# A change to a kernel

A Trainium2 kernel in raw Bass. Each change is traced through the code before it is run; then its result is given, and at the end why.

## The inputs

From the reference program:

~~~python
D_MODEL = 1024
BATCH = 1
SEQ = 256
DEPTH = 1
SB_WIDTH = D_MODEL // 2
SB_HEAD_DIM = 64
SB_HEADS = SB_WIDTH // SB_HEAD_DIM
SB_BLOCK = 128
HGRN_WIDTH = D_MODEL // 2
HGRN_HEAD_DIM = 128
HGRN_HEADS = HGRN_WIDTH // HGRN_HEAD_DIM
HGRN_CHUNK = 64
N_EXPERTS = 32
TOP_K = 4
D_FF = D_MODEL
SWIGLU_ALPHA = 1.702
SWIGLU_LIMIT = 7.0
EXPERT_BLOCK = 128
DEEPNORM_ALPHA = (2 * DEPTH) ** 0.25
DEEPNORM_BETA = (8 * DEPTH) ** -0.25
LN_EPS = 1e-5
RMS_EPS = 1e-6
IN_SPLITS = (SB_WIDTH, SB_WIDTH, SB_WIDTH, HGRN_WIDTH, HGRN_WIDTH, HGRN_WIDTH, HGRN_WIDTH, D_MODEL, D_MODEL)
IN_WIDTH = sum(IN_SPLITS)
D_CONV = D_MODEL
CONV_A_WIDTH = 3
EXPAND = 2
D_INNER = EXPAND * D_MODEL
HEAD_DIM = 64
N_HEADS = D_INNER // HEAD_DIM
N_GROUPS = 4
D_STATE = 128
SSD_CONV_WIDTH = 4
CHUNK = 128
D_XBC = D_INNER + 2 * N_GROUPS * D_STATE
D_FF_2 = 2816
FFN_CONV_WIDTH = 3
N_IN = 2 * D_MODEL + 3 * D_CONV + D_INNER + D_XBC + N_HEADS
EPS = 1e-5
DT_MIN = 1e-3
DT_MAX = 1e-1
def setup_inputs(seed=0):
    out = dict(first_inputs(seed))
    for name, value in second_inputs(seed + 1).items():
        if name != "x":
            out[name + "_2"] = value
    return out
def setup_inputs(seed=0):
    import zlib
    import numpy as np
    out = dict(_drawn_inputs(seed))
    spreads = {}
    factors = {'hgrn_lb_logits': 8.0,
     'hgrn_norm_g': 4.742,
     'router_b': 4.801,
     'expert_b_up': 8.0,
     'expert_b_down': 8.0,
     'ssd_conv_b_2': 4.252,
     'd_skip_2': 8.0,
     'ssd_norm_w_2': 5.812,
     'norm_ffn_w_2': 4.445,
     'ffn_conv_b_2': 6.36,
     'final_norm_w_2': 2.781}
    for name, (base, spread) in spreads.items():
        noise = np.random.default_rng([zlib.crc32(name.encode()), seed]).standard_normal(out[name].shape)
        drawn = base * np.exp(spread * noise) if base else spread * noise
        out[name] = __import__('jax').numpy.asarray(drawn.astype(out[name].dtype))
    for name, factor in factors.items():
        out[name] = (out[name] * factor).astype(out[name].dtype)
    return out
~~~

## The kernel

This version passes the check below. Parts that the changes do not touch are left out, as marked.

~~~python
from collections import namedtuple
from contextlib import ExitStack
import numpy as np
import concourse.bass as bass
from concourse import mybir
from concourse.alu_op_type import AluOpType as ALU
FP32 = mybir.dt.float32
F32R = mybir.dt.float32r
INT32 = mybir.dt.int32
ACT = mybir.ActivationFunctionType
LOG_EXP = "natural_log_exp_and_others"
AX = mybir.AxisListType
P = 128
T = 256
TT = T // P
D = 1024
KD = D // P
COLS = 256
# ... lines 19 to 32 left out
SHARED = ["identity", "strict_upper", "causal", "strict_lower", "ones", "mean512", "stack_iota"]
MIXER1 = ["neg_tri", "neg_diag", "neg_ones", "mean128"] + [f"level{h}" for h in HALVES]
def shape_constants():
    a, b = np.arange(P)[:, None], np.arange(P)[None, :]
    c = {
        "identity": a == b,
# ... lines 39 to 57 left out
        self.eng, self.sem, self.n = eng, sem, 0
# ... lines 59 to 64 left out
class Stream:
# ... lines 66 to 82 left out
    def lo(self, dve, q, s, size):
# ... lines 84 to 89 left out
class FrontStream:
# ... lines 91 to 110 left out
    def lo(self, dve, n):
# ... lines 112 to 121 left out
def features_out(pe, bank, w, x, j, kt, first=True, last=True, wait_k=None):
# ... lines 123 to 142 left out
class LayerNorm:
    def __init__(self, dve, own, h, stats, mv, var_ready, rstd_ready, g, b, h_ready):
        self.dve, self.own, self.h, self.stats, self.mv = dve, own, h, stats, mv
        self.var_ready, self.rstd_ready, self.g, self.b, self.h_ready = var_ready, rstd_ready, g, b, h_ready
# ... lines 147 to 159 left out
    def scale(self, t):
        self.own.wait()
        self.dve.wait_ge(self.rstd_ready, t + 1)
        self.dve.scalar_tensor_tensor(out=self.h[:, t, :], in0=self.h[:, t, :], scalar=self.mv[:, t, 3:4], in1=self.b,
                                      op0=ALU.mult, op1=ALU.add).then_inc(self.h_ready, 1)
def inverse_root(act, own, dst, tmp, src, scale, bias, signal):
    own.add(act.activation(tmp, src, ACT.Ln, scale=scale, bias=bias))
    own.wait()
    act.activation(dst, tmp, ACT.Exp, scale=-0.5).then_inc(signal, 1)
def mixer1(nc, A, s, out_dbg=None):
    with ExitStack() as ctx:
        def sb(name, shape, dt=FP32):
            return ctx.enter_context(nc.sbuf_tensor(name, shape, dt))
        sems = []
        def sem(name):
            sems.append(nc.alloc_semaphore(name))
            return sems[-1]
# ... lines 177 to 201 left out
        def C(name):
            return s.con[:, SHARED.index(name), :] if name in SHARED else con1[:, MIXER1.index(name), :]
# ... lines 204 to 239 left out
        var_ready, ln_rstd, h_ready, ht_mm, ht_out, lg_mm = (sem(n) for n in (
            "var_ready", "ln_rstd", "h_ready", "ht_mm", "ht_out", "lg_mm"))
# ... lines 242 to 257 left out
        s.alpha_identity, s.gate_t, s.g_ready, s.first_h_ready = alpha_identity, gate_t, g_ready, h_ready
# ... lines 259 to 261 left out
        def split_lo(dve, n):
            if n < N_UNITS:
                st.lo(dve, n)
        def load_slot(sp, n, src, kt, cols):
            st.load(sp, n, src, kt, cols, gemms_after[n - st.SLOTS] if n >= st.SLOTS else None)
        def sync(sp):
# ... lines 268 to 328 left out
            sp.wait_ge(h_ready, 2)
# ... lines 330 to 456 left out
        def vector(dve):
# ... lines 458 to 466 left out
            dve.tensor_scalar(alpha_identity[:, :], C("identity"), DEEPNORM_ALPHA, None, op0=ALU.mult).then_inc(alpha_ready, 1)
# ... lines 468 to 478 left out
            diag = lambda name: C(name).unsqueeze(1).unsqueeze(1).to_broadcast([P, 4, 2, P])
# ... lines 480 to 498 left out
            dve.tensor_copy(s.rows[0:16, 0, :].rearrange("p (a c) -> p a c", a=2),
                            s.dskip[0:16, :].unsqueeze(2).to_broadcast([16, 2, 64])).then_inc(rows_zero, 1)
# ... lines 501 to 543 left out
            def exponent_args(j):
                if j == 0:
                    last = hb[:, :, P - 1:P].to_broadcast([P, 4, P])
                    dve.tensor_tensor(E4[:, :, 0:P], last, hb[:, :, 0:P], ALU.subtract).then_inc(e_args, 1)
                    dve.tensor_copy(E4[:, :, P:T], hb[:, :, P:T]).then_inc(e_args, 1)
                else:
                    h = HALVES[j - 1]
                    (b0, b1), (e0, e1) = halves(b_f, h), halves(E, h)
                    ref = b0[:, :, h - 1:h].to_broadcast([P, 512 // h, h])
# ... lines 553 to 559 left out
            for j in range(10):
# ... lines 561 to 582 left out
                if 2 <= j:
                    m = j - 1
                    name = f"level{HALVES[m - 1]}" if m < 8 else "identity"
                    mask = C(name).unsqueeze(1).to_broadcast([P, 4, P])
                    places_of = C(name).bitcast(INT32).unsqueeze(1).unsqueeze(1).to_broadcast([P, 2, 2, P])
                    dve.wait_ge(lv_mm, m + 1)
                    for c in range(2):
                        src = s.bank[(2 if m % 2 else 4) + c][:, :].rearrange("p (b t) -> p b t", b=4)
                        if m == 1:
                            for hh in range(2):
                                ins = dve.tensor_tensor(score[:, 2 * c + hh, 0:3:2, :], src[:, 2 * hh:2 * hh + 2, :], mask[:, 0:2, :], ALU.mult)
                                if hh:
# ... lines 595 to 631 left out
            norm = LayerNorm(dve, own, s.h, stats, mv, var_ready, ln_rstd, ln_g, ln_b, h_ready)
# ... lines 633 to 713 left out
        def tensor(pe):
            pe.wait_ge(identity_loaded, 16)
            for t in range(TT):
                pe.wait_ge(x_loaded[t], 16)
                for k in range(KD):
                    c, i = k // 2, 2 * (k % 2) + t
                    m = pe.transpose(s.bank[2 + c][:, P * i:P * i + P], s.h[:, t, k * P:k * P + P], C("identity"))
# ... lines 721 to 733 left out
            def z_products(g):
                pe.wait_ge(evacuated[0], 2)
                pe.wait_ge(evacuated[1], 2)
                for hh in range(4):
                    h = 4 * g + hh
                    r = slice(64 * (h % 2), 64 * (h % 2) + 64)
                    if g:
                        pe.wait_ge(w_sum, hh + 1)
                    pe.matmul(s.bank[2 + hh][:, 0:256], lhsT=k_t[r, h // 2, 0:P], rhs=q_t[r, h // 2, :], start=True, stop=True)
                    pe.matmul(s.bank[2 + hh][:, 256:384], lhsT=k_t[r, h // 2, P:T], rhs=q_t[r, h // 2, P:T], start=True, stop=True).then_inc(z_mm, 1)
            def tri_products(g):
# ... lines 745 to 749 left out
                for hh in range(4):
                    bank = s.bank[2 + hh]
                    pe.matmul(bank[:, 0:128], lhsT=C("neg_tri"), rhs=spl[:, hh, 0, :], start=True, stop=True)
                    pe.matmul(bank[:, 128:256], lhsT=C("neg_tri"), rhs=spl[:, hh, 1, :], start=True, stop=False)
                    pe.matmul(bank[:, 128:256], lhsT=C("neg_ones"), rhs=spl[:, hh, 2, :], start=False, stop=True)
                    pe.matmul(bank[:, 256:384], lhsT=C("neg_tri"), rhs=spl[:, hh, 2, :], start=True, stop=True).then_inc(tri_mm, 1)
            def pv(g):
# ... lines 757 to 761 left out
                for hh in range(4):
                    h = 4 * g + hh
                    r, c = slice(64 * (h % 2), 64 * (h % 2) + 64), T * (hh // 2)
                    v = v_tok[:, :, 64 * h:64 * h + 64]
                    w = z[:, hh, :, :].rearrange("p b t -> p (b t)")
# ... lines 767 to 769 left out
            def first_gemm():
                hi, lo = st.w(0, KD, COLS)
                for t in range(TT):
                    c, out = slice(t * P, t * P + P), s.bank[0][:, T * t:T * t + T]
                    for w, x in ((hi, x_hi), (hi, x_lo), (lo, x_hi)):
                        for k in range(KD):
# ... lines 776 to 781 left out
                            if t == 0 and w is lo and k % 4 == 0:
                                pe.wait_ge((first_lo, st.lo_done)[k // 4], 1)
                            m = pe.matmul(out, lhsT=w[:, k, c], rhs=x[:, k, :], start=(w is hi and x is x_hi and k == 0), stop=(w is lo and k == KD - 1))
# ... lines 785 to 793 left out
            for i in range(3):
                pe.transpose(s.bank[6][:, P * i:P * i + P], s.rows[:, i, :], C("identity")).then_inc(tr_done, 1)
# ... lines 796 to 806 left out
            def router_bias_rows():
# ... lines 808 to 810 left out
                for k in range(KD):
                    m = pe.matmul(s.bank[6][:, 0:N_EXPERTS], lhsT=s.col("ln1_b", k).to_broadcast([P, P]), rhs=rw[:, k, :], start=(k == 0), stop=(k == KD - 1))
# ... lines 813 to 868 left out
            for gk in range(4):
                m = pe.transpose(s.bank[4][:, P * gk:P * gk + P], s.bias_rows[:, gk:512:4], C("identity"))
# ... lines 871 to 891 left out
            def keep_clock(n, bank):
                for i in range(n):
                    pe.matmul(s.bank[bank][:, 0:256], lhsT=C("identity"), rhs=s.con[:, 1:3, :].rearrange("p n c -> p (n c)"), start=True, stop=True)
            def turned_rows(t):
                pe.wait_ge(centred, t + 1)
                for c in range(2 * t, 2 * t + 2):
                    for i in range(4):
                        k = 4 * (c % 2) + i
                        m = pe.transpose(s.bank[HT_BANK[c]][:, P * i:P * i + P], s.h[:, t, k * P:k * P + P], C("identity"))
# ... lines 901 to 913 left out
            pe.wait_ge(h_ready, 1)
# ... lines 915 to 924 left out
            pe.wait_ge(h_ready, 2)
            s.residual_row(pe, 1, 0)
        return Programs(sync, gpsimd, scalar, vector, tensor), sems
def experts(nc, A, s):
    UNITS = EXPERT_UNITS
    DVE_STEPS = 5 + 2 * 2
    with ExitStack() as ctx:
        def sb(name, shape, dt=FP32):
            return ctx.enter_context(nc.sbuf_tensor(name, shape, dt))
        sems = []
        def sem(name):
            sems.append(nc.alloc_semaphore(name))
            return sems[-1]
# ... lines 938 to 962 left out
        h_ready = s.h_ready
        C = lambda name: s.con[:, SHARED.index(name), :]
# ... lines 965 to 1055 left out
        def vector_steps(dve, steps):
# ... lines 1057 to 1060 left out
            def scaled_one_hot(t):
                return dve.tensor_scalar(scaled[:, t, :, :], iota.unsqueeze(1).to_broadcast([P, 2, SLOTS]), step_cols[:, 1, t:t + 1],
# ... lines 1063 to 1081 left out
            def step(i, last=False):
                base = i * DVE_STEPS
                one_hots(i, base, last)
                dve.wait_ge(bias_now_ready, i + 1)
                for b in range(2):
                    both = pre[:, b, :, :, :]
                    dve.wait_ge(turned, i * 2 + b + 1)
                    dve.tensor_tensor(both.rearrange("p g k n -> p (g k) n").rearrange("p a (h n) -> p a h n", h=2),
                                      TB[b][:, :].rearrange("p (a h n) -> p a h n", a=4, h=2),
                                      bias_now[:, :, 2 * b:2 * b + 2].unsqueeze(3).to_broadcast([P, 4, 2, SLOTS]), ALU.add).then_inc(bank_t_read, 1)
                    dve.wait_ge(bank_t_read, i * 2 + b + 1)
                    glu, lin = pre[:, b, :, 0, :], pre[:, b, :, 1, :]
                    dve.tensor_scalar(glu, glu, 7.0, None, op0=ALU.min).then_inc(glu_ready, 1)
                    dve.tensor_scalar(lin, lin, 7.0, -7.0, op0=ALU.min, op1=ALU.max).then_inc(dve_own, 1)
                for b in range(2):
                    glu, lin = pre[:, b, :, 0, :], pre[:, b, :, 1, :]
                    g = tanh[:, b, :, :]
                    dve.wait_ge(tanh_ready, i * 2 + b + 1)
                    dve.scalar_tensor_tensor(out=g, in0=g, scalar=1.0, in1=glu, op0=ALU.add, op1=ALU.mult).then_inc(dve_own, 1)
                    dve.wait_ge(dve_own, base + (3 if last else 5) + 2 + b + 1)
                    dve.scalar_tensor_tensor(out=act_t[:, b, :, :, :].rearrange("p g h n -> p g (h n)"), in0=lin, scalar=1.0, in1=g,
                                             op0=ALU.add, op1=ALU.mult).then_inc(act_ready, 1)
                if not last:
                    bias_copy(i + 1).then_inc(bias_now_ready, 1)
# ... lines 1106 to 1117 left out
        def vector(dve):
            vector_steps(dve, None)
            own = Count(dve, ln_own)
            norm = LayerNorm(dve, own, s.h, stats, mv, var_ready, ln_rstd, ln_gb[:, 0, :], ln_gb[:, 1, :], h_ready)
# ... lines 1122 to 1130 left out
        def tensor_steps(pe, first):
# ... lines 1132 to 1145 left out
            def turn_gather(i):
                pe.wait_ge(rows_out, i)
                for q in range(4):
                    first = 256 * (q // 2) + q % 2
                    m = pe.transpose(TB[0][:, P * q:P * q + P], g_rows[:, first:256 * (q // 2) + 256:2], C("identity"))
                m.then_inc(gather_turned, 1)
            def turn_scatter():
                for t in range(TT):
                    m = pe.transpose(TB[1][:, P * t:P * t + P], scaled[:, t, :, :].rearrange("p a n -> p (a n)"), C("identity"))
# ... lines 1155 to 1176 left out
            def turn(b):
                for gk in range(4):
                    m = pe.transpose(TB[b][:, P * gk:P * gk + P], up_rows[:, b, gk:512:4], C("identity"))
# ... lines 1180 to 1188 left out
            def turn_gates():
                pe.wait_ge(s.g_ready, 2)
                for t in range(TT):
                    m = pe.transpose(U[1][0:N_EXPERTS, P * t:P * t + P], s.gate[:, t, :], C("identity"))
# ... lines 1193 to 1257 left out
                    step(0, r)
            else:
                n = n_steps(pe)
                early, last = early_round(pe), last_round(pe)
                with pe.Fori(1, early) as q:
                    for r in range(ROUND):
                        step(q, r)
                for r in range(ROUND):
                    step(early, r, False, 1)
                for r in range(ROUND):
                    step(last, r, r == ROUND - 1, 2)
                pe.wait_ge(y_out, n + 1)
                pe.wait_ge(scatter_out, n)
                for t in range(TT):
                    scatter_rows(t).then_inc(scattered, 1)
        def first_tensor(pe):
            tensor_steps(pe, True)
        def tensor(pe):
            tensor_steps(pe, False)
        return Programs(first_sync, first_gpsimd, first_scalar, first_vector, first_tensor), Programs(sync, gpsimd, scalar, vector, tensor)
def mixer2(nc, A, s):
    XBC_TAPS, A_TAPS, N_HEADS, N_GROUPS = 4, 3, 32, 4
    with ExitStack() as ctx:
        def sb(name, shape, dt=FP32):
            return ctx.enter_context(nc.sbuf_tensor(name, shape, dt))
        sems = []
        def sem(name):
            sems.append(nc.alloc_semaphore(name))
            return sems[-1]
        u_hi, u_lo = sb("u_hi", [P, KD, T], F32R), sb("u_lo", [P, KD, T], F32R)
        ya_hi, ya_lo = sb("ya_hi", [P, KD, T], F32R), sb("ya_lo", [P, KD, T], F32R)
        bcv = sb("b_c_v", [P, 24, T])
        xbc = sb("x_b_c", [P, 24, T])
        with nc.sbuf_tensor("w_dt_hi", [P, KD, N_HEADS], F32R) as w_dt_hi, nc.sbuf_tensor("w_dt_lo", [P, KD, N_HEADS], F32R) as w_dt_lo:
            pass
        zt = sb("z", [P, 16, T])
        dt_heads = zt[0:N_HEADS, 8, :]
        gates = sb("gates_2", [P, 16, T])
        x_tok = bcv[:, 8:24, :].rearrange("p a t -> p (a t)").rearrange("p (t f) -> p t f", t=TT)
        decay = bcv[:, 0:6, :].rearrange("p a t -> p (a t)").rearrange("p (r h b) -> p r h b", r=2, h=2)
        squares = [bcv[:, 6:8, :].rearrange("p a t -> p (a t)"), sb("squares", [P, 2 * T])[:, :]]
        cbm = xbc[:, 16:22, :].rearrange("p a t -> p (a t)").rearrange("p (g n) -> p g n", g=4)
        mv = sb("rms_mv", [P, TT, 3])
        w_dt, dt_bias, a_col = sb("w_dt", [P, KD, N_HEADS]), sb("dt_bias", [P, N_HEADS]), sb("a_log", [P, N_HEADS])
# ... lines 1302 to 1309 stand in the diff
        diag = rstd
        diag = diag[:, :].rearrange("p (t c) -> p t c", t=TT)
        squares_of_h = zt[:, 4:8, :].rearrange("p a t -> p (a t)")
        st = s.back
        evac_sem = [sem(f"m3_evac{i}") for i in range(4)]
        (par_loaded, half_ready, r_ready, diag_ready, ut_mm, ut_hi, ut_lo, dt_mm, dt_raw, dt_ready, acum_mm,
         shift_ready, act_own, dve_own, pool_own) = (sem("m3_" + n) for n in (
            "par_loaded", "half_ready", "r_ready", "diag_ready", "ut_mm", "ut_hi", "ut_lo", "dt_mm", "dt_raw", "dt_ready",
            "acum_mm", "shift_ready", "act_own", "dve_own", "pool_own"))
        tap_done, xbc_ready, cv_ready, conv_a, ya_ready, ya_hi_done, ya_done = (sem("m3_" + n) for n in (
            "tap_done", "xbc_ready", "cv_ready", "conv_a", "ya_ready", "ya_hi_done", "ya_done"))
        (cb_mm, cbm_ready, xt_mm, xtok_ready, row_mm, decay_ready, m_ready, y_mm, y_ready, z_tanh, gated, squared,
         ms_mm, rstd_ready, normed, y_hi, y_done) = (sem("m3_" + n) for n in (
# ... lines 1323 to 1329 stand in the diff
        cols = [2048 + COLS * c for c in range(12)] + [7168 + COLS * c for c in range(12)] + [COLS * c for c in range(4)]
        W_IN = {n: c for n, c in zip(range(28), cols)}
        W_IN.update({32 + c: 5120 + COLS * c for c in range(8)})
        W_IN.update({40 + c: 1024 + COLS * c for c in range(4)})
        S_OUT = [(c, kh) for kh in range(2) for c in range(4)]
        O_OUT = [(c, kh) for c in range(2) for kh in range(2)]
        N_UNITS = 56
        bank_seq = [(n, n % 3) for n in range(44)]
        bank_seq += [(48 + c, c) for c in range(4)]
        bank_of, use_of = {}, {}
        seen = [0, 0, 0, 0]
        for n, b in bank_seq:
            bank_of[n], use_of[n] = b, seen[b]
            seen[b] += 1
        for n in range(44, 48):
            bank_of[n], use_of[n] = bank_of[n + 4], use_of[n + 4]
        def split_hi(act, n):
            st.hi(act, n // 3, n % 3, KD * COLS, n - 2 if n >= 3 else None)
        def split_lo(dve, n):
            st.lo(dve, n // 3, n % 3, KD * COLS)
        def pair(t, c):
            return t[:, 2 * c:2 * c + 2, :].rearrange("p a t -> p (a t)")
        def load_step_widths(sp):
            sp.dma_start(w_dt[:, :, :], A["w_in_2"][0].rearrange("(k p) n -> p k n", p=P)[:, :, 10240:10272]).then_inc(par_loaded, 16)
            sp.dma_start(dt_bias[:, :], A["dt_bias_2"][0].partition_broadcast(P)).then_inc(par_loaded, 16)
            sp.dma_start(a_col[:, :], A["a_log_2"][0].partition_broadcast(P)).then_inc(par_loaded, 16)
        s.load_step_widths = load_step_widths
        def sync(sp):
            w_in = A["w_in_2"][0].rearrange("(k p) n -> p k n", p=P)
            def unit(n):
                if n in W_IN:
                    return w_in[:, :, W_IN[n]:W_IN[n] + COLS]
                if n < 32:
                    return A["w_a_out_2"][0].rearrange("(k p) n -> p k n", p=P)[:, :, COLS * (n - 28):COLS * (n - 27)]
                if n < 52:
                    cb, kh = S_OUT[n - 44]
                    return A["w_s_out_2"][0].rearrange("(a k p) n -> a p k n", p=P, k=KD)[kh, :, :, COLS * cb:COLS * cb + COLS]
                c, kh = O_OUT[n - 52]
                return A["w_o_2"][0].rearrange("(k p) n -> p k n", p=P)[:, 4 * kh:4 * kh + 4, 512 * c:512 * c + 512]
            for n in range(3, 52):
                st.load(sp, n // 3, n % 3, unit(n), KD, COLS)
# ... lines 1371 to 1376 stand in the diff
            for j in range(4):
                c = pair(bcv, 4 + j)
                pool.tensor_tensor(c, c, pair(bcv, 8 + j), ALU.mult).then_inc(cv_ready, 1)
            for j in range(4):
                pool.wait_ge(conv_a, j + 1)
                pool.wait_ge(cv_ready, 4)
                pool.tensor_tensor(pair(bcv, j), pair(bcv, j), pair(bcv, 8 + j), ALU.mult).then_inc(ya_ready, 1)
            for g in range(N_GROUPS):
                y = xbc[:, 4 * g:4 * g + 4, :].rearrange("p a t -> p (a t)")
                pool.wait_ge(y_ready, 4 * g + 4)
                pool.wait_ge(evac_sem[(33 + 2 * g) % 3], use_of[33 + 2 * g] + 1)
                pool.wait_ge(evac_sem[(32 + 2 * g) % 3], use_of[32 + 2 * g] + 1)
                pool.tensor_tensor(y, y, zt[:, 4 * g:4 * g + 4, :].rearrange("p a t -> p (a t)"), ALU.mult).then_inc(gated, 1)
                if g < N_GROUPS - 1:
                    pool.wait_ge(squared, 2 * g + 2)
                    pool.tensor_tensor(squares[0], squares[0], squares[1], ALU.add).then_inc(squares_added, 1)
                pool.wait_ge(rstd_ready, g + 1)
                pool.wait_ge(gated, g + 1)
                pool.tensor_tensor(xbc[:, 4 * g:4 * g + 4, :], xbc[:, 4 * g:4 * g + 4, :],
                                   rstd[:, :].unsqueeze(1).to_broadcast([P, 4, T]), ALU.mult).then_inc(normed, 1)
        def scalar(act):
            own = Count(act, act_own)
            split_hi(act, 1)
            act.wait_ge(par_loaded, 48)
            act.activation(w_dt_hi[:, :, :], w_dt[:, :, :], ACT.Copy).then_inc(w_dt_split, 1)
            for t in range(TT):
                act.wait_ge(s.h_ready, t + 1)
                own.add(act.activation(squares_of_h, s.h[:, t, :], ACT.Square, accum_out=mv[:, t, 0:1]))
                own.wait()
                inverse_root(act, own, mv[:, t, 2:3], mv[:, t, 1:2], mv[:, t, 0:1], 1.0 / D, s.eps_ln, r_ready)
                act.wait_ge(r_ready, t + 1)
                act.activation(diag[:, t, :], C("identity"), ACT.Copy, scale=mv[:, t, 2:3]).then_inc(diag_ready, 1)
            for k in range(KD):
                act.wait_ge(ut_mm, k // 2 + 1)
                act.activation(u_hi[:, k, :], s.bank[3 + k // 2][:, T * (k % 2):T * (k % 2) + T], ACT.Copy, scale=s.col("norm_mix_w_2", k)).then_inc(ut_hi, 1)
            split_hi(act, 2)
            act.wait_ge(dt_heads_mm, 1)
            act.activation(dt_heads, s.bank[7][0:N_HEADS, P:P + T], ACT.Copy).then_inc(dt_copied, 1)
            act.preload_act_table_set(LOG_EXP)
            act.wait_ge(dt_raw, 1)
            own.add(act.activation(dt_tmp[:, :, :], dt[:, :, :], ACT.Abs))
            own.wait()
            own.add(act.activation(dt_tmp[:, :, :], dt_tmp[:, :, :], ACT.Exp, scale=-1.0))
# ... lines 1420 to 1443 left out
            def decays(p):
# ... lines 1445 to 1447 left out
                for hh in range(2):
                    h, row = 2 * p + hh, s.bank[3 + p % 2][:, T * hh:T * hh + T]
                    for b, c in ((0, slice(0, P)), (1, slice(P, T)), (2, slice(P, T))):
                        own.add(act.activation(decay[:, p % 2, hh, P * b:P * b + P], row[:, c], ACT.Relu, scale=-1.0,
                                               bias=shift[:, b, h:h + 1]))
                own.wait()
                both = decay[:, p % 2, :, :].rearrange("p h b -> p (h b)")
                act.activation(both, both, ACT.Exp, scale=-1.0).then_inc(decay_ready, 1)
            def group_squares(g):
                act.wait_ge(gated, g + 1)
                for c in range(2):
                    act.activation(squares[c], pair(xbc, 2 * g + c), ACT.Square, scale=0.5).then_inc(squared, 1)
            def group_rstd(g):
                act.preload_act_table_set(LOG_EXP)
                act.wait_ge(ms_mm, g + 1)
                if g:
                    act.wait_ge(normed, g)
                own.add(act.activation(rstd[:, :], s.bank[7][:, 0:T], ACT.Ln, bias=s.eps_ln))
                own.wait()
                act.activation(rstd[:, :], rstd[:, :], ACT.Exp, scale=-0.5).then_inc(rstd_ready, 1)
            def group_hi(g):
                act.wait_ge(normed, g + 1)
                if g == 2:
                    act.wait_ge(st.gemm_done, 44)
                dst = ya_hi if g < 2 else u_hi
                for i in range(4):
                    act.activation(dst[:, 4 * (g % 2) + i, :], xbc[:, 4 * g + i, :], ACT.Copy,
                                   scale=half_w[:, 4 * g + i:4 * g + i + 1]).then_inc(y_hi, 1)
            for n in range(24, 44):
                if n == 28:
                    decays(0)
                if 28 <= n < 43:
                    decays(n - 27)
                if n < 28:
                    evac(n, pair(gates, n - 24), ACT.Tanh, 0.5)
                elif n < 32:
                    act.wait_ge(st.gemm_done, n + 1)
                elif n < 40:
                    evac(n, pair(zt, n - 32), ACT.Tanh, 0.5, z_tanh)
                else:
                    evac(n, pair(gates, n - 36), ACT.Tanh, 0.5)
                split_hi(act, n + 3)
                if n == 24:
                    act.wait_ge(acum_mm, 1)
# ... lines 1492 to 1498 stand in the diff
                    if n == at + 1:
                        group_rstd(g)
                    if n == at + 2 and g < 2:
                        group_hi(g)
            group_squares(3)
            group_hi(2)
            split_hi(act, 47)
            group_rstd(3)
            group_hi(3)
            for n in range(45, 55):
                if n < 51:
                    split_hi(act, n + 3)
                if 48 <= n < 52:
                    act.wait_ge(merged, n - 47)
                    act.activation(pair(ya_hi, n - 48), pair(gates, n - 44), ACT.Copy, scale=0.5).then_inc(merged_hi, 1)
                if n >= 51:
                    split_hi(act, n + 3)
        def vector(dve):
            own = Count(dve, dve_own)
            step = own.add
            split_lo(dve, 0)
            step(dve.tensor_scalar(half_w[:, :], s.colrange("ssd_norm_w_2", 0, 16), 0.5, None, op0=ALU.mult))
            dve.wait_ge(w_dt_split, 1)
            dve.tensor_tensor(w_dt_lo[:, :, :], w_dt[:, :, :], w_dt_hi[:, :, :].bitcast(FP32), ALU.subtract).then_inc(w_dt_split, 1)
            for k in range(KD):
                dve.wait_ge(ut_hi, 2 * (k // 2) + 2)
                dve.scalar_tensor_tensor(out=u_lo[:, k, :], in0=s.bank[3 + k // 2][:, T * (k % 2):T * (k % 2) + T], scalar=s.col("norm_mix_w_2", k),
                                         in1=u_hi[:, k, :].bitcast(FP32), op0=ALU.mult, op1=ALU.subtract).then_inc(ut_lo, 1)
            for n in range(1, 3):
                split_lo(dve, n)
            dve.wait_ge(dt_mm, 1)
            dve.wait_ge(par_loaded, 48)
            dve.tensor_tensor(dt[:, :, :], s.bank[7][:, 0:64].rearrange("p (t h) -> p t h", t=TT),
                              dt_bias[:, :].unsqueeze(1).to_broadcast([P, TT, N_HEADS]), ALU.add).then_inc(dt_raw, 1)
            dve.wait_ge(dt_raw, 2)
            dve.scalar_tensor_tensor(out=dt[:, :, :], in0=dt[:, :, :], scalar=0.0, in1=dt_tmp[:, :, :], op0=ALU.max, op1=ALU.add).then_inc(dt_ready, 1)
            dve.wait_ge(dt_ready, 1)
            dve.scalar_tensor_tensor(out=loga[:, :, :], in0=dt[:, :, :], scalar=-1.0, in1=a_col[:, :].unsqueeze(1).to_broadcast([P, TT, N_HEADS]),
                                     op0=ALU.mult, op1=ALU.mult).then_inc(dt_ready, 1)
            for n in range(3, 15):
                split_lo(dve, n)
            def conv_a_part(j):
                dve.wait_ge(cv_ready, 4)
# ... lines 1542 to 1565 left out
                                                       in1=o, op0=ALU.mult, op1=ALU.add)
                        if d == XBC_TAPS - 1 and t == 1:
                            ins.then_inc(evac_sem[n % 3], 1)
                        else:
                            step(ins)
                    own.wait()
                split_lo(dve, n + 3)
                if m % 3 == 0:
                    conv_a_part(m // 3)
                if m >= 3 and m % 3 == 2:
                    ya_low(m // 3 - 1)
            def masked_cb(g):
                dve.wait_ge(cb_mm, g + 1)
                dve.wait_ge(cb_mm, 4)
                src, dst = s.bank[3 + g], cbm[:, g, :]
                step(dve.tensor_tensor(dst[:, 0:P], src[:, 0:P], C("causal"), ALU.mult))
                step(dve.tensor_copy(dst[:, P:T], src[:, P:T]))
                dve.tensor_tensor(dst[:, T:T + P], src[:, T:T + P], C("causal"), ALU.mult).then_inc(cbm_ready, 1)
            def x_tokens(f):
                t, q = f // 4, f % 4
                dve.wait_ge(xt_mm, f + 1)
                dve.tensor_tensor(x_tok[:, t, 512 * q:512 * q + 512].rearrange("p (h d) -> p h d", d=64),
                                  s.bank[3 + f % 4][:, :].rearrange("p (h d) -> p h d", d=64),
                                  dt[:, t, 8 * q:8 * q + 8].unsqueeze(2).to_broadcast([P, 8, 64]), ALU.mult).then_inc(xtok_ready, 1)
            def weigh(p):
                dve.wait_ge(decay_ready, p + 1)
                m = decay[:, p % 2, :, :]
                dve.tensor_tensor(m, m, cbm[:, p // 4, :].unsqueeze(1).to_broadcast([P, 2, 384]), ALU.mult).then_inc(m_ready, 1)
            def y_out(p):
                dve.wait_ge(y_mm, p + 1)
                dve.scalar_tensor_tensor(out=xbc[:, p, :], in0=xbc[:, p, :], scalar=s.cols[:, 0, p:p + 1], in1=s.bank[5 + p % 2][:, 0:T],
                                         op0=ALU.mult, op1=ALU.add).then_inc(y_ready, 1)
            def group_lo(g):
                dst_hi, dst_lo = (ya_hi, ya_lo) if g < 2 else (u_hi, u_lo)
                for i in range(4):
                    dve.wait_ge(y_hi, 4 * g + i + 1)
                    k = 4 * (g % 2) + i
                    dve.scalar_tensor_tensor(out=dst_lo[:, k, :], in0=xbc[:, 4 * g + i, :], scalar=half_w[:, 4 * g + i:4 * g + i + 1],
                                             in1=dst_hi[:, k, :].bitcast(FP32), op0=ALU.mult, op1=ALU.subtract).then_inc(y_done, 1)
            for n in range(24, 44):
                if n == 24:
                    ya_low(3)
                if n == 25:
                    for g in range(4):
# ... lines 1610 to 1616 stand in the diff
                    for f in range(4):
                        x_tokens(4 * (n - 26) + f)
                if n >= 28:
                    weigh(n - 28)
                    if n > 28:
                        y_out(n - 29)
                b = bank_of[n]
                if 28 <= n < 32:
                    g = pair(gates, n - 28)
                    dve.wait_ge(st.gemm_done, n + 1)
                    dve.scalar_tensor_tensor(out=g, in0=g, scalar=1.0, in1=s.bank[b][:, :], op0=ALU.add, op1=ALU.mult).then_inc(evac_sem[b], 1)
                if 32 <= n < 40:
                    g = pair(zt, n - 32)
                    dve.wait_ge(z_tanh, n - 31)
                    dve.scalar_tensor_tensor(out=g, in0=g, scalar=1.0, in1=s.bank[b][:, :], op0=ALU.add, op1=ALU.mult).then_inc(evac_sem[b], 1)
                split_lo(dve, n + 3)
                for g, at in ((0, 37), (1, 40)):
                    if n == at:
                        group_lo(g)
            y_out(15)
            group_lo(2)
            split_lo(dve, 47)
            group_lo(3)
            for n in range(45, 52):
                if n >= 48:
                    cb, b = S_OUT[n - 44][0], bank_of[n]
                    g, a = pair(gates, 4 + cb), pair(gates, cb)
                    dve.wait_ge(st.gemm_done, n + 1)
                    dve.scalar_tensor_tensor(out=g, in0=g, scalar=1.0, in1=s.bank[b][:, :], op0=ALU.add, op1=ALU.mult).then_inc(evac_sem[b], 1)
                    dve.wait_ge(evac_sem[b], use_of[n] + 1)
                    dve.tensor_tensor(g, g, a, ALU.add).then_inc(merged, 1)
                    dve.wait_ge(merged_hi, cb + 1)
                    dve.scalar_tensor_tensor(out=pair(ya_lo, cb), in0=g, scalar=0.5, in1=pair(ya_hi, cb).bitcast(FP32),
                                             op0=ALU.mult, op1=ALU.subtract).then_inc(merged_done, 1)
                split_lo(dve, n + 3)
            split_lo(dve, 55)
            for c in range(2):
                for t in range(TT):
                    if t == 0:
                        dve.wait_ge(out_first, c + 1)
                    else:
                        dve.wait_ge(st.gemm_done, 52 + 2 * c + 2)
                    hc = s.h[:, t, 512 * c:512 * c + 512]
                    dve.tensor_tensor(hc, hc, s.bank[4 + 2 * c + t][:, :], ALU.add).then_inc(h_done, 1)
                split_lo(dve, 56 + c)
        def tensor(pe):
            for i in range(6):
                pe.matmul(s.bank[1][:, :], lhsT=C("identity"), rhs=s.con[:, 1:5, :].rearrange("p n c -> p (n c)"), start=True, stop=True)
            pe.wait_ge(s.h_ready, 2)
            for t in range(TT):
                pe.wait_ge(diag_ready, t + 1)
                for k in range(KD):
                    m = pe.matmul(s.bank[3 + k // 2][:, T * (k % 2) + P * t:T * (k % 2) + P * t + P], lhsT=s.h[:, t, k * P:k * P + P], rhs=diag[:, t, :], start=True, stop=True)
                    if t == 1 and k % 2:
                        m.then_inc(ut_mm, 1)
            def gemm(q, i, bank, x, first=True, last=True, used=None, wait_k=None):
                pe.wait_ge(st.lo_done, q * 3 + i + 1)
                if first and not (isinstance(used, int) and used == 0):
                    pe.wait_ge(evac_sem[bank], used)
                features_out(pe, s.bank[bank], st.w(i, KD, COLS), x, 0, KD, first, last, wait_k).then_inc(st.gemm_done, 1)
            def unit(n, x, **kw):
                gemm(n // 3, n % 3, bank_of[n], x, used=use_of[n], **kw)
            u, ya = (u_hi, u_lo), (ya_hi, ya_lo)
            unit(0, u, wait_k=lambda k: pe.wait_ge(ut_lo, k + 1))
            pe.wait_ge(w_dt_split, 2)
            for k in range(KD):
                m = product3(pe, s.bank[7][0:N_HEADS, P:P + T], (w_dt_hi[:, k, :], w_dt_lo[:, k, :]), (u_hi[:, k, :], u_lo[:, k, :]), k == 0, k == KD - 1)
            m.then_inc(dt_heads_mm, 1)
            unit(1, u)
            pe.wait_ge(dt_copied, 1)
            for t in range(TT):
                m = pe.transpose(s.bank[7][:, 32 * t:32 * t + 32], dt_heads[:, P * t:P * t + P], C("identity")[0:N_HEADS, 0:N_HEADS])
            m.then_inc(dt_mm, 1)
            unit(2, u)
            with pe.Fori(1, 8) as q:
                for i in range(3):
                    gemm(q, i, i, u, used=q)
            def row_sums(p):
                if p >= 2:
# ... lines 1696 to 1702 stand in the diff
                pe.wait_ge(m_ready, p + 1)
                if p >= 2:
                    pe.wait_ge(y_ready, p - 1)
                for hh in range(2):
                    r, f = slice(64 * hh, 64 * hh + 64), slice(64 * (2 * p + hh), 64 * (2 * p + hh) + 64)
                    bank, w = s.bank[5 + p % 2], decay[:, p % 2, hh, :]
                    pe.matmul(bank[r, 0:T], lhsT=x_tok[:, 0, f], rhs=w[:, 0:T], start=True, stop=False)
                    m = pe.matmul(bank[r, P:T], lhsT=x_tok[:, 1, f], rhs=w[:, T:T + P], start=False, stop=True)
                m.then_inc(y_mm, 1)
            def mean_squares(g):
                if g < N_GROUPS - 1:
                    parts = 2
                    pe.wait_ge(squares_added, g + 1)
                else:
                    parts = 4
                    pe.wait_ge(squared, 2 * g + 2)
                for i in range(parts):
                    m = pe.matmul(s.bank[7][:, 0:T], lhsT=C("mean512"), rhs=squares[i // 2][:, T * (i % 2):T * (i % 2) + T], start=(i == 0), stop=(i == parts - 1))
                m.then_inc(ms_mm, 1)
            for n in range(24, 28):
                unit(n, u)
                if n == 24:
                    pe.wait_ge(dt_ready, 2)
                    pe.matmul(s.bank[7][:, 0:32], lhsT=C("causal"), rhs=loga[:, 0, :], start=True, stop=True)
                    pe.matmul(s.bank[7][:, 32:64], lhsT=C("strict_lower"), rhs=loga[:, 0, :], start=True, stop=True)
                    pe.matmul(s.bank[7][:, 64:96], lhsT=C("causal"), rhs=loga[:, 1, :], start=True, stop=True)
                    for t in range(TT):
                        for part in range(2):
                            m = pe.matmul(s.bank[7][N_HEADS * part:N_HEADS * part + N_HEADS, P + P * t:2 * P + P * t], lhsT=loga[:, t, :], rhs=C("causal"), start=True, stop=True)
                    m.then_inc(acum_mm, 1)
                if n == 25:
                    pe.wait_ge(xbc_ready, 12)
                    for g in range(N_GROUPS):
                        b_t, c_t = xbc[:, 16 + g, :], xbc[:, 20 + g, :]
                        pe.matmul(s.bank[3 + g][:, 0:T], lhsT=b_t[:, 0:P], rhs=c_t, start=True, stop=True)
                        pe.matmul(s.bank[3 + g][:, T:T + P], lhsT=b_t[:, P:T], rhs=c_t[:, P:T], start=True, stop=True).then_inc(cb_mm, 1)
                if n in (26, 27):
                    for f in range(4 * (n - 26), 4 * (n - 26) + 4):
                        pe.wait_ge(cbm_ready, f + 1) if f < 4 else pe.wait_ge(xtok_ready, f - 3)
                        if f == 0:
                            pe.wait_ge(ya_done, 4)
                        t, q = f // 4, f % 4
                        for i in range(4):
                            m = pe.transpose(s.bank[3 + f % 4][:, P * i:P * i + P], xbc[:, 4 * q + i, P * t:P * t + P], C("identity"))
# ... lines 1747 to 1752 stand in the diff
                    pe.wait_ge(xtok_ready, 6)
                if n + 1 < 44:
                    row_sums(n - 27)
                unit(n, ya if n < 32 else u)
                for g, at in ((0, 35), (1, 38), (2, 42)):
                    if n == at:
                        mean_squares(g)
                if n == 28:
                    pe.wait_ge(xtok_ready, 8)
                scan_out(n - 28)
            pe.wait_ge(y_done, 8)
            for n in range(44, 48):
                if n == 46:
                    mean_squares(3)
                if n == 47:
                    pe.wait_ge(decay_ready, 16)
                unit(n, ya, last=False)
            pe.wait_ge(y_done, 16)
            for n in range(48, 52):
                unit(n, u, first=False)
            def merged_part(part, k):
                if part == 0:
                    pe.wait_ge(merged_done, k // 2 + 1)
                return ya[part][:, k, :]
            for n in range(52, 56):
                c, kh = O_OUT[n - 52]
                pe.wait_ge(st.lo_done, n + 1)
                rows_out(pe, s.bank[4 + 2 * c:6 + 2 * c], st.w(n % 3, 4, 512), 4, lambda part, k: merged_part(part, 4 * kh + k),
                         kh == 0, kh == 1, out_first, st.gemm_done)
        return Programs(sync, gpsimd, scalar, vector, tensor)
def ffn(nc, A, s):
    D_FF, TAPS = 2816, 3
    KF = D_FF // P
    UP_UNITS, DOWN_K = 2 * D_FF // COLS, (4, 4, 4, 4, 4, 2)
    N_UNITS = UP_UNITS + 2 * len(DOWN_K)
    with ExitStack() as ctx:
        def sb(name, shape, dt=FP32):
            return ctx.enter_context(nc.sbuf_tensor(name, shape, dt))
        sems = []
        def sem(name):
            sems.append(nc.alloc_semaphore(name))
            return sems[-1]
        v_hi, v_lo = sb("v_hi", [P, KD, T], F32R), sb("v_lo", [P, KD, T], F32R)
# ... lines 1796 to 1801 left out
        C = lambda name: s.con[:, SHARED.index(name), :]
# ... lines 1803 to 1818 left out
        def split_lo(dve, n):
            if n < N_UNITS:
                st.lo(dve, (BASE + n) // 3, (BASE + n) % 3, size(n))
# ... lines 1822 to 1857 left out
        def scalar(act):
            own = Count(act, act_own)
            act.preload_act_table_set(LOG_EXP)
            for c in range(2):
                for t in range(TT):
                    square_half(act, own, 0, t, c, s.h_done)
                    if c:
                        root_of(act, own, 0, t)
                        act.activation(diag[:, t, :], C("identity"), ACT.Copy, scale=mv[:, t, 4:5]).then_inc(diag_ready, 1)
# ... lines 1867 to 1981 left out
def whole_block(nc, A, out):
    with ExitStack() as ctx:
        def sb(name, shape, dt=FP32):
            return ctx.enter_context(nc.sbuf_tensor(name, shape, dt))
        s = Shared()
        s.bank = [ctx.enter_context(nc.psum_tensor(f"bank{i}", [P, 512], FP32)) for i in range(8)]
# ... lines 1988 to 2029 left out
        with nc.sbuf_tensor("expert_weights", [P, 3, KD * 512], FP32) as s.expert_weights, \
# ... lines 2031 to 2044 left out
            s.h_ready = nc.alloc_semaphore("m2_h_ready")
# ... lines 2046 to 2070 left out
        s.back = Stream(s, nc.alloc_semaphore, "back", w_hi, w_lo)
# ... lines 2072 to 2116 left out
~~~

## The check

Each version is built for the chip and then run in the instruction-level simulator with its race detector on. The run must end, and the outputs must be finite and agree with the reference within bounds. A version can fail by a data race, a semaphore race, a deadlock, NaN or inf, wrong values, a read of memory that it has not written, or a refusal by the build. The simulator fills memory that was never written with NaN and refuses most reads of bytes that still belong to an earlier tile.

## Change 1, to the kernel above

~~~diff
--- before.py
+++ after.py
@@ -1302,8 +1302,8 @@
         dt, loga = sb("dt", [P, TT, N_HEADS]), sb("log_a", [P, TT, N_HEADS])
         dt_tmp = sb("dt_tmp", [P, TT, N_HEADS])
         shift = sb("decay_shift", [P, 3, N_HEADS])
-        acum = sb("acum_hi_lo", [2 * N_HEADS, T], F32R)
-        pick = sb("pick_head", [2 * N_HEADS, N_HEADS], F32R)
+        acum = sb("acum_hi_lo", [P, T], F32R)
+        pick = sb("pick_head", [P, N_HEADS], F32R)
         rstd = sb("group_rstd", [P, T])
         half_w = sb("half_norm_w", [P, 16])
         C = lambda name: s.con[:, SHARED.index(name), :]
@@ -1323,7 +1323,7 @@
             "cb_mm", "cbm_ready", "xt_mm", "xtok_ready", "row_mm", "decay_ready", "m_ready", "y_mm", "y_ready", "z_tanh",
             "gated", "squared", "ms_mm", "rstd_ready", "normed", "y_hi", "y_done"))
         w_dt_split, dt_heads_mm, dt_copied = sem("m3_w_dt_split"), sem("m3_dt_heads_mm"), sem("m3_dt_copied")
-        squares_added = sem("m3_squares_added")
+        squares_added, rest_zero = sem("m3_squares_added"), sem("m3_rest_zero")
         merged, merged_hi, merged_done, out_first, h_done = (sem("m3_" + n) for n in (
             "merged", "merged_hi", "merged_done", "out_first", "h_done"))
         s.h_done = h_done
@@ -1371,6 +1371,9 @@
             for n in range(52, N_UNITS):
                 st.load(sp, n // 3, n % 3, unit(n), 4, 512)
         def gpsimd(pool):
+            pool.wait_ge(s.h_ready, 2)
+            pool.memset(acum[2 * N_HEADS:P, :], 0.0).then_inc(rest_zero, 1)
+            pool.memset(pick[2 * N_HEADS:P, :], 0.0).then_inc(rest_zero, 1)
             pool.wait_ge(evac_sem[2], 4)
             pool.wait_ge(evac_sem[1], 4)
             pool.wait_ge(evac_sem[0], 4)
@@ -1492,7 +1495,7 @@
                     for b, scale in ((0, 1.0), (1, -1.0), (2, 1.0)):
                         own.add(act.activation(shift[:, b, :], s.bank[7][:, 32 * b:32 * b + 32], ACT.Copy, scale=scale))
                     own.wait()
-                    act.activation(acum[:, :], s.bank[7][0:2 * N_HEADS, P:P + T], ACT.Copy).then_inc(shift_ready, 1)
+                    act.activation(acum[0:2 * N_HEADS, :], s.bank[7][0:2 * N_HEADS, P:P + T], ACT.Copy).then_inc(shift_ready, 1)
                 for g, at in ((0, 34), (1, 37), (2, 41)):
                     if n == at:
                         group_squares(g)
@@ -1610,7 +1613,7 @@
                         masked_cb(g)
                     dve.wait_ge(shift_ready, 1)
                     lo = slice(N_HEADS, 2 * N_HEADS)
-                    step(dve.tensor_tensor(pick[:, :], C("identity")[0:2 * N_HEADS, 0:N_HEADS], C("identity")[0:2 * N_HEADS, lo], ALU.add))
+                    step(dve.tensor_tensor(pick[0:2 * N_HEADS, :], C("identity")[0:2 * N_HEADS, 0:N_HEADS], C("identity")[0:2 * N_HEADS, lo], ALU.add))
                     own.wait()
                     dve.tensor_tensor(acum[lo, :], s.bank[7][lo, P:P + T], acum[lo, :].bitcast(FP32), ALU.subtract).then_inc(shift_ready, 1)
                 if n in (26, 27):
@@ -1696,7 +1699,7 @@
                     pe.wait_ge(decay_ready, p - 1)
                 for hh in range(2):
                     h = 2 * p + hh
-                    out, head = s.bank[3 + p % 2][:, T * hh:T * hh + T], pick[:, h:h + 1].to_broadcast([2 * N_HEADS, P])
+                    out, head = s.bank[3 + p % 2][:, T * hh:T * hh + T], pick[:, h:h + 1].to_broadcast([P, P])
                     m = pe.matmul(out, lhsT=head, rhs=acum[:, :], start=True, stop=True)
                 m.then_inc(row_mm, 1)
             def scan_out(p):
@@ -1747,6 +1750,7 @@
                         m.then_inc(xt_mm, 1)
             pe.wait_ge(xtok_ready, 5)
             pe.wait_ge(shift_ready, 2)
+            pe.wait_ge(rest_zero, 2)
             row_sums(0)
             for n in range(28, 44):
                 if n == 28:
~~~

### Trace

**Step 1. The diff, hunk by hunk.**
- 1302: `acum` goes from `[2 * N_HEADS, T]` = [64, 256] to [128, 256] F32R, and `pick` from [64, 32] to [128, 32] F32R.
- 1323: a new semaphore `rest_zero`, named `m3_rest_zero`.
- 1371: at the head of `gpsimd`, a wait on `s.h_ready` for 2, then a memset of `acum[64:128, :]` and one of `pick[64:128, :]`, each adding 1 to `rest_zero`.
- 1492: the ACT copy from bank 7 names `acum[0:64, :]`.
- 1610: the DVE add names `pick[0:64, :]`.
- 1696: `head` is broadcast to [128, 128] instead of [64, 128], and `rhs=acum[:, :]` now covers 128 partitions.
- 1747: PE waits for `rest_zero` 2 before `row_sums(0)`.

**Step 2. Space.** A tile of fewer partitions still reserves its bytes on all 128. `acum` takes 256 * 4 = 1024 bytes per partition before and after, and `pick` takes 32 * 4 = 128 both times. Growth is zero, so no later tile moves.

**Step 3. Who writes each byte that PE now reads?** The matmul reads `pick[0:128, h]` and `acum[0:128, 0:256]`.
- `acum` 0..63 is written by ACT at n == 24 from `s.bank[7][0:2 * N_HEADS, P:P + T]`. Partitions 32..63 are then rewritten by DVE through `acum[lo, :]`, with lo = 32..64.
- `acum` 64..127 is written by the first memset.
- `pick` 0..63 is written by the DVE add, and 64..127 by the second memset.

The union is 0..127 for each tile, with all 256 and all 32 columns. No partition is left holding NaN.

**Step 4. Are those writes finished before the read?** PE runs `pe.wait_ge(shift_ready, 2)` and then `pe.wait_ge(rest_zero, 2)`. The first increment of `shift_ready` is ACT's acum copy. The second is DVE's subtraction, issued after `dve.wait_ge(shift_ready, 1)`. The pick add goes through `step` and is closed by `own.wait()` before that subtraction, so value 2 covers it. `rest_zero` has exactly two printed increments, attached to the two memsets, and the wait asks for both, so neither alone can meet it. The Trainium skill's GPSIMD page says an instruction completes when all eight cores are done and its writes have landed in SBUF, which makes the increment a true signal. Later calls, `row_sums(1)` to `row_sums(15)`, come after on the PE queue, and nothing printed rewrites either tile.

**Step 5. Values.** For h = 0, column 0 of `pick` is 1 at partitions 0 and 32. For h = 17 it is 1 at 17 and 49, and for h = 31 at 31 and 63. All else below 64 is 0, and 64..127 is 0 from the memset. The product is therefore hi[h] + lo[h] plus 64 terms of 0 * 0. In the middle trip p = 8, h = 16 and 17 write columns 0..255 and 256..511 of bank 3. The last, p = 15, uses h = 30 and 31 in bank 4. Output shapes, banks and start flags are unchanged, so the sums equal the earlier ones.

**Step 6. Is the wider matmul legal?** Contraction is 128 for both operands, both start at partition 0, both are F32R, and the output is [128, 256] in one half of one bank. `pick[:, h:h + 1]` is [128, 1], and the broadcast to [128, 128] changes only the free dimension. This is the full height of the array.

**Step 7. The memsets as operands.** GpSimd writes SBUF, never PSUM here. Start partition 64 belongs to core 4, and 64 partitions reach 127. Element size is 4 bytes with unit step, so alignment holds. Is a memset with an F32R destination accepted? ACT and DVE already write F32R directly in the printed code, as in `act.activation(w_dt_hi...)`, but no F32R memset is printed. The Trainium skill lists memset among GpSimd's operations and states no dtype limit for it. This remains unproved, a residual build risk.

**Step 8. Do the memsets strike bytes still in use by an earlier phase?** mixer2 tiles may lie over tiles of the expert phase. Previously nothing wrote `acum` or `pick` until n = 24 or 25; now the write comes much earlier. The guard is `pool.wait_ge(s.h_ready, 2)`. In the expert phase `LayerNorm.scale(t)` attaches one increment per t to the final write of `s.h[:, t, :]`, so 2 is reached only after both halves are normalised. That follows the statistics, which need the expert results from the last `scatter_rows`, and ACT's `inverse_root`, awaited through `rstd_ready`. The printed expert work of PE and DVE feeds that chain. ACT uses the same kind of wait before writing `squares_of_h`. The allocation and tail lines of the experts are left out, so a stray late reader cannot be ruled out. The printed chain gives an order for the main consumers.

**Step 9. Overlap inside mixer2.** The early memory trick concerns `w_dt_hi` and `w_dt_lo`, which give way to `zt`; `acum` and `pick` are allocated later, outside that scope, and stay live. Could ACT's copy or DVE's add meet the memset? ACT touches 0..63, DVE 0..63 or 32..63, and Pool 64..127: disjoint partitions. The memsets need no order with them.

**Step 10. Deadlock.** Pool now waits for `s.h_ready` 2 first. Its former first wait was `evac_sem[2]` for 4, which needs GEMMs that PE issues only after its own `pe.wait_ge(s.h_ready, 2)`. So the new wait is met earlier than the old one, and nothing before h_ready needs this Pool program in the printed lines. PE's `rest_zero` wait sits after the unit-27 work, long after Pool could run two memsets. Pool does not wait on PE before them, so there is no cycle.

**Step 11. Semaphores.** `s.h_ready` gains one more waiter, not an increment. Whether it is cleared later is in lines left out. Printed Pool work for mixer2 waits on events after it, and PE cannot pass `rest_zero` until Pool has passed the h_ready wait, so later stages dependent on PE's scan follow it. One more semaphore is allocated; the total cannot be formed from the printed lines.

**Step 12. Weighing.** No certain fault was met. Data coverage, order, values and progress close on printed lines. The riskiest new access is the early Pool write of `acum[64:128, :]` over possibly reused bytes, closed as far as visible by `pool.wait_ge(s.h_ready, 2)`. Its read is closed by `pe.wait_ge(rest_zero, 2)`. Smaller doubts are a builder objection to an F32R memset and the semaphore total. The forecast is that the version passes.

Verdict before the run: it passes the check (chance of passing: 80 in 100).

### Result

The version was refused by the build.

~~~text
AssertionError: memset: ap has dtype dt.float32r, which MEMSET cannot write (the compiler back end fails NEFF generation with NCC_IXCG864, an ISA check); memset a float32 bitcast of the access pattern instead, ap.bitcast(dt.float32), which fills it with the constant's float32 bits (a float32r matmul truncates the low 12 mantissa bits of whatever the tile holds)
  line 2118, in kernel: whole_block(nc, args, outs[0])
  line 2084, in whole_block: @block.gpsimd
  line 2087, in _: mixer_programs.gpsimd(pool)
  line 1375, in gpsimd: pool.memset(acum[2 * N_HEADS:P, :], 0.0).then_inc(rest_zero, 1)
~~~

## Trying a fix

Step 7 left this open as its residual build risk. The message settles it: MEMSET cannot write dt.float32r, and line 1375, the memset of `acum[2 * N_HEADS:P, :]`, is refused with NCC_IXCG864 named. The memset of `pick` on the next line has the same dtype. Both need a float32 bitcast of the destination.

~~~diff
--- before.py
+++ after.py
@@ -1373,6 +1373,6 @@
         def gpsimd(pool):
             pool.wait_ge(s.h_ready, 2)
-            pool.memset(acum[2 * N_HEADS:P, :], 0.0).then_inc(rest_zero, 1)
-            pool.memset(pick[2 * N_HEADS:P, :], 0.0).then_inc(rest_zero, 1)
+            pool.memset(acum[2 * N_HEADS:P, :].bitcast(FP32), 0.0).then_inc(rest_zero, 1)
+            pool.memset(pick[2 * N_HEADS:P, :].bitcast(FP32), 0.0).then_inc(rest_zero, 1)
             pool.wait_ge(evac_sem[2], 4)
             pool.wait_ge(evac_sem[1], 4)
~~~

Both memsets then write FP32, which the message itself recommends, and zero has the same bits in either dtype, so the truncated low mantissa bits do not matter. Bytes, counts and waits stay as they were. The risks left are ones the build stop could hide: a late expert-phase reader or writer of the reused bytes that `s.h_ready` does not order, or a complaint about float32r data produced by a float32 write. They weigh moderately. Chance of passing: 77 in 100.

The patched version failed with a data race.

~~~text
RaceCondition: Serialization hazard (Pool instruction with Q7 core 0 writing SBUF partitions 64-79 then Pool instruction with Q7 core 4 writing SBUF partitions 64-79): the earlier instruction is Pool instruction #9 and engine Pool is only synchronized with Pool instructions through #7 when the current instruction issues; two Q7 cores both reading, or both writing, the same 16 SBUF partitions at the same time can corrupt data and hang the Pool engine (seen on trn2 hardware). Make the Pool engine wait for the earlier instruction's completion before it issues the current one.
Earlier instruction:
I-3719 :  PL Memset out=[dt.float32@pick_head_set+2048:[[32, 64], [1, 32]]] mode=Const constant=0  update:S[m3_rest_zero]++1
Current instruction:
[cut]
~~~

### A second try, on top of the first

The first fault is gone: both memsets are built, and a second fault that the refusal hid now shows. A Pool compute instruction counts its Q7 cores from the operand's start partition. So instruction #9, the `pick` memset, whose output starts at partition 64 and spans 64, has core 0 write 64-79. The current instruction is cut, but it writes 64-79 with core 4, so its operand starts at 0. Likely it is the first `cv_ready` product on `pair(bcv, 4 + j)`, next in `gpsimd`. The `evac_sem` waits say nothing of the memsets, so Pool is synchronised only through #7. The added memsets at `2 * N_HEADS:P` set it off; step 7 took core 4 for them. Pool must await both increments of `rest_zero` before any product. The two memsets share a start and need no wait between them.

~~~diff
--- before.py
+++ after.py
@@ -1375,4 +1375,5 @@
             pool.memset(acum[2 * N_HEADS:P, :].bitcast(FP32), 0.0).then_inc(rest_zero, 1)
             pool.memset(pick[2 * N_HEADS:P, :].bitcast(FP32), 0.0).then_inc(rest_zero, 1)
+            pool.wait_ge(rest_zero, 2)
             pool.wait_ge(evac_sem[2], 4)
             pool.wait_ge(evac_sem[1], 4)
~~~

The wait follows both memsets on Pool's own queue, so count 2 is always reached, and no later Pool product can issue while core 0 still writes 64-79. It adds no increment, byte or cycle of waits. The memsets themselves raised no hazard against earlier Pool work, which was synchronised through #7. A late fault in the wider matmul or a reader of reused bytes could still show, but the simulator has already passed both memsets. Chance of passing: 88 in 100.

The patched version passed the check.

The run confirms that the bitcasts together with `pool.wait_ge(rest_zero, 2)` pass the check; the patched version was not run on a chip. The patch cures both faults and keeps the whole change. It only orders the two memsets before the Pool products behind them. That the current instruction is the first `cv_ready` product remains, as the try says, only likely.

## Why change 1 failed

Two rules decide the case. The first comes from the build's message: MEMSET cannot write float32r. A float32 bitcast covers the same bytes, and 0.0 is all zero bits, so the truncation that the message mentions changes nothing. The printed lines held no memset of `acum` or `pick` before the change.

The second fault was hidden by the refusal. Two different Q7 cores may not write the same 16 partitions at once. The Trainium skill's GPSIMD page adds that consecutive Pool instructions are not a barrier between the cores: one core may start its share of the next instruction while another still works on the last. Before the change the printed Pool products of `mixer2` all started at partition 0 and covered 128 partitions, so each group of 16 kept the same core. Memsets on the upper half shift that assignment, and only a wait on their completion or an explicit drain separates them from a full-height product.

On a chip. The build refuses this version, so no program exists and nothing reaches a chip.

The trace in hindsight. Step 7 asked the right question for the first fault: "Is a memset with an F32R destination accepted?" It then leaned on direct F32R writes such as `act.activation(w_dt_hi...)`. Those are ACT and DVE compute instructions; that they may write float32r shows nothing about MEMSET. The doubt stayed open, yet step 12 called it a smaller one and named the early write over reused bytes as the riskiest access.

The same step decided the second fault wrongly with "Start partition 64 belongs to core 4". Counted from the operand's start partition, partitions 64 to 79 fall to core 0. On the count of step 7 the memsets would agree with the full-height products. Step 9 compared the memsets with ACT and DVE only, and step 4 looked only at the reader on PE; neither asked which Pool instruction follows on its own queue. So step 12 was wrong to say that order closes on printed lines: nothing made the memsets complete before the next Pool product. The patched version adds that missing wait.

To carry over. When a change adds a memset on a tile declared float32r, check the dtype that MEMSET itself may write; activations and tensor operations that write float32r do not settle it. A zero fill through a float32 bitcast gives the same zero bytes.
